# A change to a kernel

A Trainium2 kernel in Tile. Each change is traced through the code before it is run; then its result is given, and at the end why.

## The inputs

From the reference program:

~~~python
D_MODEL = 1024
BATCH = 1
SEQ = 512
DEPTH = 1
ROPE_THETA = 500000.0
EPS = 1e-6
Q_BLOCK = 128
D_FF = 2816
MLA_HEADS = 8
MLA_Q_RANK = 256
MLA_KV_RANK = 128
MLA_NOPE = 64
MLA_ROPE = 32
MLA_V = 64
MLA_WIDTH = MLA_HEADS * MLA_V
DIFF_HEADS = 4
DIFF_HEAD_DIM = 64
DIFF_ROT = DIFF_HEAD_DIM // 4
DIFF_WIDTH = DIFF_HEADS * 2 * DIFF_HEAD_DIM
IN_SPLITS = (MLA_Q_RANK, MLA_KV_RANK, MLA_ROPE, DIFF_WIDTH, DIFF_WIDTH, DIFF_WIDTH, D_MODEL, D_MODEL)
IN_COLS = sum(IN_SPLITS)
kernel_name = "hybrid_mla_diffattn_gated_macaron"
_first_inputs = setup_inputs
_narrow_inputs = setup_inputs
~~~

The reference program's inputs, by name, type and shape:

~~~text
x: float32 [1, 512, 1024]
positions: int32 [1, 512]
ffn1_norm: float32 [1, 1024]
ffn1_w_gate: float32 [1, 1024, 2816]
ffn1_w_up: float32 [1, 1024, 2816]
ffn1_w_down: float32 [1, 2816, 1024]
mix_norm: float32 [1, 1024]
w_in: float32 [1, 1024, 4000]
mla_q_norm: float32 [1, 256]
mla_w_uq: float32 [1, 256, 768]
mla_kv_norm: float32 [1, 128]
mla_w_ukv: float32 [1, 128, 1024]
diff_lam_q1: float32 [1, 64]
diff_lam_k1: float32 [1, 64]
diff_lam_q2: float32 [1, 64]
diff_lam_k2: float32 [1, 64]
diff_subln: float32 [1, 128]
w_proj_mla: float32 [1, 512, 1024]
w_proj_diff: float32 [1, 512, 1024]
w_out: float32 [1, 1024, 1024]
ffn2_norm: float32 [1, 1024]
ffn2_w_gate: float32 [1, 1024, 2816]
ffn2_w_up: float32 [1, 1024, 2816]
ffn2_w_down: float32 [1, 2816, 1024]
final_norm: float32 [1024]
~~~

## The kernel

This version passes the check below.

~~~python
import math
from contextlib import ExitStack
import concourse.bass as bass
import concourse.tile as tile
from concourse import mybir
from concourse._compat import with_exitstack
F32 = mybir.dt.float32
F32R = mybir.dt.float32r
I32 = mybir.dt.int32
AF = mybir.ActivationFunctionType
ALU = mybir.AluOpType
AX = mybir.AxisListType
P = 128
T = 512
NB = T // P
DM = 1024
KT = DM // P
FF = 2816
FT = FF // P
EPS = 1e-6
NH = 8
NOPE = 64
ROPE = 32
VD = 64
DH = 4
HD = 64
ROT = 16
MLA_SCALE = (NOPE + ROPE) ** -0.5
DIFF_SCALE = HD ** -0.5
LAM_INIT = 0.8 - 0.6 * math.exp(-0.3 * 0)
TWO_PI = 2.0 * math.pi
C1 = 6.28125
C2 = TWO_PI - C1
PI_LO = 3.1415925
MAGIC = 12582912.0
RSQRT_MAGIC = float(0x5F3759DF)
BIG = 1e30
BF16 = mybir.dt.bfloat16
EN = mybir.EngineType
WARM = 10
CUT = 448
MLA_LAG = 2
MLA_FILL = (2, 2, 3, 3)
DIFF_FILL = 3
def as_f32(ap):
    return ap.bitcast(F32)
@with_exitstack
def hybrid_layer_kernel(ctx: ExitStack, tc: tile.TileContext, x, positions,
                        ffn1_norm, ffn1_w_gate, ffn1_w_up, ffn1_w_down, mix_norm, w_in,
                        mla_q_norm, mla_w_uq, mla_kv_norm, mla_w_ukv,
                        diff_lam_q1, diff_lam_k1, diff_lam_q2, diff_lam_k2, diff_subln,
                        w_proj_mla, w_proj_diff, w_out,
                        ffn2_norm, ffn2_w_gate, ffn2_w_up, ffn2_w_down, final_norm,
                        rope_const, out):
    nc = tc.nc
    vec, act, pool, pe = nc.vector, nc.scalar, nc.gpsimd, nc.tensor
    const = ctx.enter_context(tc.tile_pool(name="const", bufs=1))
    small = ctx.enter_context(tc.tile_pool(name="small", bufs=4))
    wraw = ctx.enter_context(tc.tile_pool(name="wraw", bufs=2))
    wspl = ctx.enter_context(tc.tile_pool(name="wspl", bufs=3))
    psum = ctx.enter_context(tc.tile_pool(name="psum", bufs=2, space=bass.MemoryType.PSUM))
    BANKS = dict(gb=2, sc=3, tp=2, pv=1)
    def bank(tag="gb"):
        return psum.tile([P, T], F32, name="bank_" + tag, tag=tag, bufs=BANKS[tag])
    ident = const.tile([P, P], F32, name="ident")
    pool.memset(ident, 1.0)
    pool.affine_select(out=ident, in_=ident, compare_op=ALU.is_equal, fill=0.0, base=0,
                       pattern=[[-1, P]], channel_multiplier=1)
    ones = const.tile([P, 1], F32, name="ones")
    pool.memset(ones, 1.0)
    cmask = const.tile([P, T], F32, name="cmask")
    pool.memset(cmask, 0.0)
    pool.affine_select(out=cmask[:, T - P:T], in_=cmask[:, T - P:T], compare_op=ALU.is_ge, fill=-BIG,
                       base=0, pattern=[[-1, P]], channel_multiplier=1)
    def load(view, eng=None):
        _, a, b = view.shape
        t = wraw.tile([P, a, b], F32, name="raw", tag="raw")
        (eng or nc.sync).dma_start(out=t, in_=view)
        return t
    def split(src, eng=None):
        shape = list(src.shape)
        hi = wspl.tile(shape, F32R, name="whi", tag="whi")
        lo = wspl.tile(shape, F32R, name="wlo", tag="wlo")
        act.copy(hi, src)
        (eng or vec).tensor_tensor(out=lo, in0=src, in1=as_f32(hi), op=ALU.subtract)
        return hi, lo
    def kview(w, c0, c1):
        return w[0].rearrange("(a p) n -> p a n", p=P)[:, :, c0:c1]
    def mm3(ps, wh, wl, xh, xl, start, stop):
        pe.matmul(ps, wl, xh, start=start, stop=False)
        pe.matmul(ps, wh, xh, start=False, stop=False)
        pe.matmul(ps, wh, xl, start=False, stop=stop)
    def gemm(ps, whl, sel, xs):
        wh, wl = whl
        n = len(xs)
        for k, (xh, xl) in enumerate(xs):
            mm3(ps, sel(wh, k), sel(wl, k), xh, xl, k == 0, k == n - 1)
    def gemm_steps(ps, whl, sel, xs):
        wh, wl = whl
        n = len(xs)
        for k, (xh, xl) in enumerate(xs):
            mm3(ps, sel(wh, k), sel(wl, k), xh, xl, k == 0, k == n - 1)
            if k < n - 1:
                yield
    def kcols(w, k):
        return w[:, k, :]
    gain_groups = (((ffn1_norm, "ffn1", 8),),
                   ((mix_norm, "mix", 8), (ffn2_norm, "ffn2", 8), (mla_q_norm, "q", 2), (mla_kv_norm, "kv", 1),
                    (diff_subln, "sub", 1)))
    gains = {}
    def load_gains(where, group, eng):
        rows = sum(n for _, _, n in group)
        grow = where.tile([rows, P], F32, name="grow", tag=f"grow{rows}")
        r0 = 0
        for ap, name, n in group:
            eng.dma_start(out=grow[r0:r0 + n, :], in_=ap.rearrange("o (a p) -> (o a) p", p=P))
            r0 += n
        return grow
    def turn_gains(group, grow):
        rows = grow.shape[0]
        gc = const.tile([P, rows], F32, name="gc", tag=f"gc{rows}")
        ps = bank("pv")
        pe.transpose(ps[:, 0:rows], grow, ident[0:rows, 0:rows])
        vec.tensor_copy(gc, ps[:, 0:rows])
        r0 = 0
        for _, name, n in group:
            gains[name] = gc[:, r0:r0 + n]
            r0 += n
    def gain(name, k):
        return gains[name][:, k:k + 1]
    def rsqrt_cols(ssq, inv_n, n, name):
        v = small.tile([P, n], F32, name="rs_v")
        vec.tensor_scalar(out=v, in0=ssq, scalar1=inv_n, scalar2=EPS, op0=ALU.mult, op1=ALU.add)
        i = small.tile([P, n], I32, name="rs_i")
        vec.tensor_scalar(out=i, in0=v.bitcast(I32), scalar1=1, scalar2=None, op0=ALU.logical_shift_right)
        y = small.tile([P, n], F32, name=name, tag="rs_y")
        vec.tensor_scalar(out=y.bitcast(I32), in0=i, scalar1=-1.0, scalar2=RSQRT_MAGIC,
                          op0=ALU.mult, op1=ALU.add)
        h = small.tile([P, n], F32, name="rs_h")
        vec.tensor_scalar(out=h, in0=v, scalar1=-0.5, scalar2=None, op0=ALU.mult)
        for _ in range(3):
            t = small.tile([P, n], F32, name="rs_t")
            vec.tensor_tensor(out=t, in0=y, in1=y, op=ALU.mult)
            vec.tensor_tensor(out=t, in0=t, in1=h, op=ALU.mult)
            vec.scalar_tensor_tensor(out=y, in0=t, scalar=1.5, in1=y, op0=ALU.add, op1=ALU.mult)
        return y
    def bcast_cols(r):
        ps = bank("sc")
        for tb in range(NB):
            pe.matmul(ps[:, tb * P:(tb + 1) * P], r[:, tb:tb + 1].broadcast_to([P, P]), ident,
                      start=True, stop=True)
        return ps
    def ssq_cols(sq):
        ps = bank("sc")
        for tb in range(NB):
            pe.matmul(ps[:, tb:tb + 1], sq[:, tb * P:(tb + 1) * P], ones, start=True, stop=True)
        return ps[:, 0:NB]
    Rb = const.tile([P, T], F32, name="Rb")
    dram = ctx.enter_context(tc.tile_pool(name="dram", bufs=1, space=bass.MemoryType.DRAM))
    x1d = dram.tile([KT, P, T], F32, name="x1d")
    xg_stack = ExitStack()
    xgp = xg_stack.enter_context(tc.tile_pool(name="xgp", bufs=KT))
    ffn1_stack = ExitStack()
    xpool = ffn1_stack.enter_context(tc.tile_pool(name="xpool", bufs=1))
    work = ffn1_stack.enter_context(tc.tile_pool(name="work", bufs=2))
    xt = [xpool.tile([P, T], F32, name=f"xt{k}") for k in range(KT)]
    def gain_split(src, gain):
        xh = xgp.tile([P, T], F32R, name="xh", tag="xh")
        xl = xgp.tile([P, T], F32R, name="xl", tag="xl")
        act.activation(xh, src, AF.Copy, scale=gain)
        vec.scalar_tensor_tensor(out=xl, in0=src, scalar=gain, in1=as_f32(xh), op0=ALU.mult, op1=ALU.subtract)
        return xh, xl
    def set_R(r):
        ps = bcast_cols(r)
        vec.tensor_copy(Rb, ps)
    tbl = ExitStack()
    tcs = tbl.enter_context(tc.tile_pool(name="tcs", bufs=1, side="right"))
    tbl_a = ExitStack()
    tqk = tbl_a.enter_context(tc.tile_pool(name="tqk", bufs=1, side="right"))
    with tc.tile_pool(name="xnat", bufs=1) as xnp:
        xn = xnp.tile([P, NB, DM], F32, name="xn")
        xv = x[0].rearrange("(b p) d -> p b d", p=P)
        grow1 = load_gains(xnp, gain_groups[0], act)
        grow2 = load_gains(xnp, gain_groups[1], pool)
        early = []
        for c in range(4):
            cs = slice(c * 256, (c + 1) * 256)
            nc.sync.dma_start(out=xn[:, :, cs], in_=xv[:, :, cs])
            if c == 0:
                early.append(load(kview(ffn1_w_gate, 0, P)))
        early.append(load(kview(ffn1_w_up, 0, P)))
        warm = xnp.tile([P, T], BF16, name="warm")
        vec.memset(warm, 0.0)
        with tc.manual_schedule(engines={EN.PE, EN.Activation, EN.DVE}):
            ps_first = [bank(), bank()]
            first_w = [[xnp.tile([P, KT, P], F32R, name=f"first_{n}{j}") for n in ("hi", "lo")] for j in range(2)]
            xg = []
            tps = {}
            def turn(*ks):
                for k in ks:
                    ps = tps[k] = bank(("sc", "tp", "sc", "tp", "sc", "pv", "sc", "tp")[k])
                    for tb in range(NB):
                        pe.transpose(ps[:, tb * P:(tb + 1) * P], xn[:, tb, k * P:(k + 1) * P], ident)
            def first_gemm(j, *ks):
                wh, wl = first_w[j]
                for k in ks:
                    mm3(ps_first[j], wh[:, k, :], wl[:, k, :], xg[k][0], xg[k][1], k == 0, k == KT - 1)
            def split_x(*ks):
                for k in ks:
                    xg.append(gain_split(tps[k], gain("ffn1", k)))
            def split_w(j, halves=(0, 1)):
                wh, wl = first_w[j]
                for h in halves:
                    ks = slice(4 * h, 4 * h + 4)
                    act.copy(wh[:, ks, :], early[j][:, ks, :])
                    vec.tensor_tensor(out=wl[:, ks, :], in0=early[j][:, ks, :], in1=as_f32(wh[:, ks, :]),
                                      op=ALU.subtract)
            def keep_x(*ks):
                for k in ks:
                    act.copy(xt[k], tps[k])
            for _ in range(WARM):
                pe.matmul(ps_first[1], warm[:, 0:P], warm, start=True, stop=True)
            turn(0, 1)
            turn_gains(gain_groups[0], grow1)
            turn(2, 3)
            split_w(0, (0,))
            split_x(0, 1)
            split_w(0, (1,))
            first_gemm(0, 0, 1)
            split_x(2, 3)
            keep_x(0, 1)
            turn(4, 5)
            first_gemm(0, 2, 3)
            split_x(4, 5)
            keep_x(2, 3)
            split_w(1)
            turn(6, 7)
            first_gemm(0, 4, 5)
            split_x(6, 7)
            first_gemm(1, 0, 1, 2, 3)
            keep_x(4, 5, 6, 7)
            first_gemm(0, 6, 7)
            first_gemm(1, 4, 5, 6, 7)
            ssq = small.tile([P, NB], F32, name="ssq0")
            for tb in range(NB):
                junk = xnp.tile([P, DM], F32, name="junk", tag=f"junk{tb % 2}")
                if tb % 2:
                    act.activation(junk, xn[:, tb, :], AF.Square, accum_out=ssq[:, tb:tb + 1])
                else:
                    vec.tensor_tensor_reduce(out=junk, in0=xn[:, tb, :], in1=xn[:, tb, :], scale=1.0, scalar=0.0,
                                             op0=ALU.mult, op1=ALU.add, accum_out=ssq[:, tb:tb + 1])
            turn_gains(gain_groups[1], grow2)
        r0 = rsqrt_cols(ssq, 1.0 / DM, NB, "r0")
        subg = const.tile([P, 1], F32, name="subg")
        vec.tensor_scalar(out=subg, in0=gain("sub", 0), scalar1=1.0 - LAM_INIT, scalar2=None, op0=ALU.mult)
    def sumsq_add(work, acc, k, src):
        if k == 0:
            vec.tensor_tensor(out=acc, in0=src, in1=src, op=ALU.mult)
        else:
            sq = work.tile([P, T], F32, name="sq", tag="sq")
            act.activation(sq, src, AF.Square)
            vec.tensor_tensor(out=acc, in0=acc, in1=sq, op=ALU.add)
    def ffn_up(work, hp, w_gate, w_up, xg, r, first=None, extra=None):
        hs = []
        def finish(ps_g, ps_u):
            g = work.tile([P, T], F32, name="g", tag="g")
            u = work.tile([P, T], F32, name="u", tag="u")
            vec.tensor_tensor(out=g, in0=ps_g, in1=Rb, op=ALU.mult)
            act.activation(g, g, AF.Silu)
            vec.tensor_tensor(out=u, in0=ps_u, in1=Rb, op=ALU.mult)
            vec.scalar_tensor_tensor(out=g, in0=g, scalar=0.5, in1=u, op0=ALU.mult, op1=ALU.mult)
            hh = hp.tile([P, T], F32R, name="hh", tag="hh")
            hl = hp.tile([P, T], F32R, name="hl", tag="hl")
            act.copy(hh, g)
            vec.tensor_tensor(out=hl, in0=g, in1=as_f32(hh), op=ALU.subtract)
            hs.append((hh, hl))
        f = 0 if first is None else 1
        while f < FT:
            if extra is not None:
                extra(f)
            n = 1 if f % 2 else 2
            raw_g = load(kview(w_gate, f * P, (f + n) * P))
            raw_u = load(kview(w_up, f * P, (f + n) * P))
            for s in range(n):
                ps_g, ps_u = (bank("tp"), bank("sc")) if (f + s) % 2 else (bank(), bank())
                gemm(ps_g, split(raw_g[:, :, s * P:(s + 1) * P]), kcols, xg)
                if r is not None:
                    set_R(r)
                    r = None
                gemm(ps_u, split(raw_u[:, :, s * P:(s + 1) * P]), kcols, xg)
                if first is not None:
                    finish(*first)
                    first = None
                finish(ps_g, ps_u)
            f += n
        return hs
    rc = const.tile([P, 20], F32, name="rc")
    pool.dma_start(out=rc, in_=rope_const)
    tables = [(tqk if j < 3 else tcs).tile([P, T], F32, name=f"table{j}") for j in range(5)]
    t_even, t_odd, t_kr, t_cos, t_sin = tables
    def rope_table(f):
        j = f // 2 - 2
        if f % 2 or not 0 <= j < 5:
            return
        c = rc[:, 4 * j:4 * j + 4]
        t = tables[j]
        pos = work.tile([P, T], I32, name="pos", tag="sq")
        pool.dma_start(out=pos, in_=positions[0].partition_broadcast(P))
        a = work.tile([P, T], F32, name="ang", tag="g")
        kk = work.tile([P, T], F32, name="kk", tag="u")
        vec.tensor_copy(a, pos)
        vec.tensor_scalar(out=a, in0=a, scalar1=c[:, 0:1], scalar2=None, op0=ALU.mult)
        vec.tensor_scalar(out=kk, in0=a, scalar1=c[:, 1:2], scalar2=1.0 / TWO_PI, op0=ALU.add, op1=ALU.mult)
        vec.tensor_scalar(out=kk, in0=kk, scalar1=MAGIC, scalar2=None, op0=ALU.add)
        vec.tensor_scalar(out=kk, in0=kk, scalar1=MAGIC, scalar2=None, op0=ALU.subtract)
        vec.scalar_tensor_tensor(out=a, in0=kk, scalar=-C1, in1=a, op0=ALU.mult, op1=ALU.add)
        vec.scalar_tensor_tensor(out=a, in0=kk, scalar=-C2, in1=a, op0=ALU.mult, op1=ALU.add)
        vec.tensor_scalar(out=a, in0=a, scalar1=c[:, 1:2], scalar2=PI_LO, op0=ALU.add, op1=ALU.min)
        vec.tensor_scalar(out=a, in0=a, scalar1=-PI_LO, scalar2=None, op0=ALU.max)
        act.activation(t, a, AF.Sin)
        vec.tensor_scalar(out=t, in0=t, scalar1=c[:, 2:3], scalar2=c[:, 3:4], op0=ALU.mult, op1=ALU.add)
    with tc.tile_pool(name="h1", bufs=FT) as hp:
        hs = ffn_up(work, hp, ffn1_w_gate, ffn1_w_up, xg, r0, ps_first, rope_table)
        xg = []
        acc = work.tile([P, T], F32, name="acc", tag="u")
        wd = ffn1_w_down[0].rearrange("(a p) n -> p a n", p=P)
        for n2 in range(KT // 2):
            pss = [bank(), bank()]
            for f0, f1 in ((0, 8), (8, 16), (16, 22)):
                raw = load(wd[:, f0:f1, n2 * 256:(n2 + 1) * 256])
                for s in range(2):
                    wh, wl = split(raw[:, :, s * P:(s + 1) * P])
                    for f in range(f0, f1):
                        mm3(pss[s], wh[:, f - f0, :], wl[:, f - f0, :], hs[f][0], hs[f][1], f == 0, f == FT - 1)
            for s in range(2):
                k = n2 * 2 + s
                vec.tensor_tensor(out=xt[k], in0=xt[k], in1=pss[s], op=ALU.add)
                pool.dma_start(out=x1d[k], in_=xt[k])
                xg.append(gain_split(xt[k], gain("mix", k)))
                sumsq_add(work, acc, k, xt[k])
    r1 = rsqrt_cols(ssq_cols(acc), 1.0 / DM, NB, "r1")
    r1c = const.tile([P, NB], F32, name="r1c")
    vec.tensor_copy(r1c, r1)
    ffn1_stack.close()
    off = dict(cq=0, ckv=256, kr=384, dq=416, dk=928, dv=1440, gm=1952, gd=2976)
    mix = ExitStack()
    ymp = mix.enter_context(tc.tile_pool(name="ymp", bufs=NH // 2))
    ep = mix.enter_context(tc.tile_pool(name="ep", bufs=3))
    zp = mix.enter_context(tc.tile_pool(name="zp", bufs=2))
    qad = dram.tile([DH, 4, 64, T], F32, name="qad")
    kad = dram.tile([DH, 4, 64, T], F32, name="kad")
    kld = dram.tile([DH, P, T], F32, name="kld")
    gd_ = {nm: dram.tile([KT, P, T], F32, name=f"{nm}_d") for nm in ("gm", "gd")}
    dvd = dram.tile([P, DH, NB, 2, P], F32, name="dvd")
    mla = ExitStack()
    ml = mla.enter_context(tc.tile_pool(name="ml", bufs=1))
    lat = ExitStack()
    lt = lat.enter_context(tc.tile_pool(name="lt", bufs=1))
    tmp_stack = ExitStack()
    tp = tmp_stack.enter_context(tc.tile_pool(name="tp", bufs=1))
    def lat_norm(pss, gname, inv_n, name):
        hls = []
        sqa = ep.tile([P, T], F32, name="lsq", tag="e")
        for j, ps in enumerate(pss):
            z = ep.tile([P, T], F32, name="z", tag="e")
            vec.tensor_tensor(out=z, in0=ps, in1=Rb, op=ALU.mult)
            zh = lt.tile([P, T], F32R, name=f"{name}h{j}")
            zl = lt.tile([P, T], F32R, name=f"{name}l{j}")
            g = gain(gname, j)
            act.activation(zh, z, AF.Copy, scale=g)
            vec.scalar_tensor_tensor(out=zl, in0=z, scalar=g, in1=as_f32(zh), op0=ALU.mult, op1=ALU.subtract)
            hls.append((zh, zl))
            if j == 0:
                act.activation(sqa, z, AF.Square)
            else:
                act.activation(z, z, AF.Square)
                vec.tensor_tensor(out=sqa, in0=sqa, in1=z, op=ALU.add)
        return hls, rsqrt_cols(ssq_cols(sqa), inv_n, NB, f"r_{name}")
    raw = load(kview(w_in, 0, 256))
    ps_cq = [bank(), bank()]
    gemm(ps_cq[0], split(raw[:, :, 0:P]), kcols, xg)
    gemm(ps_cq[1], split(raw[:, :, P:2 * P]), kcols, xg)
    set_R(r1)
    raw = load(kview(w_in, 256, 416))
    ps_ckv = bank("tp")
    gemm(ps_ckv, split(raw[:, :, 0:P]), kcols, xg)
    cq, rq = lat_norm(ps_cq, "q", 1.0 / 256, "cq")
    wkr = tp.tile([P, KT, P], F32R, name="wkr")
    for d, s0, s1 in ((0, 0, 32), (32, 16, 32), (48, 0, 16)):
        n = s1 - s0
        src = raw[:, :, P + s0:P + s1]
        act.copy(wkr[:, :, d:d + n], src)
        vec.tensor_tensor(out=wkr[:, :, 64 + d:64 + d + n], in0=src, in1=as_f32(wkr[:, :, d:d + n]),
                          op=ALU.subtract)
    ps_k = bank("tp")
    for k in range(KT):
        pe.matmul(ps_k, wkr[:, k, :], xg[k][0], start=(k == 0), stop=False)
        pe.matmul(ps_k, wkr[:, k, :], xg[k][1], start=False, stop=(k == KT - 1))
    rq_ps = bcast_cols(rq)
    ckv, rkv = lat_norm([ps_ckv], "kv", 1.0 / 128, "ckv")
    ch, cl = ckv[0]
    for t in (t_even, t_odd):
        vec.tensor_tensor(out=t, in0=t, in1=rq_ps, op=ALU.mult)
    for t in (t_kr, t_cos, t_sin):
        vec.tensor_tensor(out=t, in0=t, in1=Rb, op=ALU.mult)
    rep = tp.tile([P, P], F32, name="rep")
    vec.tensor_copy(rep[:, 0:32], ident[:, 0:32])
    for j in range(1, 4):
        vec.tensor_tensor(out=rep[:, 0:32], in0=rep[:, 0:32], in1=ident[:, 32 * j:32 * j + 32], op=ALU.add)
    for j in range(1, 4):
        vec.tensor_copy(rep[:, 32 * j:32 * j + 32], rep[:, 0:32])
    krt = tp.tile([P, T], F32, name="krt")
    vec.tensor_tensor(out=krt, in0=ps_k, in1=t_kr, op=ALU.mult)
    ps_kr = bank("sc")
    pe.matmul(ps_kr, rep, krt, start=True, stop=True)
    kt_h = [ml.tile([P, T], F32R, name=f"kth{o}") for o in range(2)]
    kt_l = [ml.tile([P, T], F32R, name=f"ktl{o}") for o in range(2)]
    for o in range(2):
        rows = slice(64, 128) if o == 0 else slice(0, 64)
        act.copy(kt_h[o][rows, :], ps_kr[rows, :])
        vec.tensor_tensor(out=kt_l[o][rows, :], in0=ps_kr[rows, :], in1=as_f32(kt_h[o][rows, :]), op=ALU.subtract)
    pss = [bank(t) for t in ("gb", "gb", "tp", "pv")]
    dvv = w_in[0].rearrange("(a p) n -> p a n", p=P)[:, :, off["dv"]:off["dv"] + 512]
    for k4 in range(2):
        raw = load(dvv[:, 4 * k4:4 * k4 + 4, :])
        for k2 in range(2):
            wh, wl = split(raw[:, 2 * k2:2 * k2 + 2, :])
            for kk in range(2):
                k = 4 * k4 + 2 * k2 + kk
                for tb in range(NB):
                    ts = slice(tb * P, (tb + 1) * P)
                    xh, xl = xg[k][0][:, ts], xg[k][1][:, ts]
                    pe.matmul(pss[tb], xh, wl[:, kk, :], start=(k == 0), stop=False)
                    pe.matmul(pss[tb], xh, wh[:, kk, :], start=False, stop=False)
                    pe.matmul(pss[tb], xl, wh[:, kk, :], start=False, stop=(k == KT - 1))
    rkvb = lt.tile([P, T], F32, name="rkvb")
    vec.tensor_copy(rkvb, bcast_cols(rkv))
    lamv = tp.tile([P, 4, HD], F32, name="lamv")
    for j, ap in enumerate((diff_lam_q1, diff_lam_k1, diff_lam_q2, diff_lam_k2)):
        pool.dma_start(out=lamv[:, j, :], in_=ap[0].partition_broadcast(P))
    nlam = const.tile([P, 1], F32, name="nlam")
    lsum = small.tile([P, 2], F32, name="lsum")
    for j in range(2):
        lj = small.tile([P, HD], F32, name="lj", bufs=1)
        vec.tensor_tensor(out=lj, in0=lamv[:, 2 * j, :], in1=lamv[:, 2 * j + 1, :], op=ALU.mult)
        vec.tensor_reduce(out=lsum[:, j:j + 1], in_=lj, axis=AX.X, op=ALU.add)
    act.activation(lsum, lsum, AF.Exp)
    vec.tensor_tensor(out=nlam, in0=lsum[:, 0:1], in1=lsum[:, 1:2], op=ALU.subtract)
    vec.tensor_scalar(out=nlam, in0=nlam, scalar1=-1.0, scalar2=-LAM_INIT, op0=ALU.mult, op1=ALU.add)
    for tb in range(NB):
        vh = zp.tile([P, T], F32R, name="vh", tag="zh")
        vl = zp.tile([P, T], F32R, name="vl", tag="zl")
        act.activation(vh, pss[tb], AF.Copy, scale=r1c[:, tb:tb + 1])
        vec.scalar_tensor_tensor(out=vl, in0=pss[tb], scalar=r1c[:, tb:tb + 1], in1=as_f32(vh),
                                 op0=ALU.mult, op1=ALU.subtract)
        nc.sync.dma_start(out=dvd[:, :, tb, 0, :], in_=as_f32(vh).rearrange("p (h c) -> p h c", c=P))
        nc.sync.dma_start(out=dvd[:, :, tb, 1, :], in_=as_f32(vl).rearrange("p (h c) -> p h c", c=P))
    tmp_stack.close()
    rawq = wraw.tile([P, 2, NH, NOPE + ROPE], F32, name="rawq", tag="raw")
    nc.sync.dma_start(out=rawq, in_=mla_w_uq[0].rearrange("(a p) (h c) -> p a h c", p=P, c=NOPE + ROPE))
    uqh = [wspl.tile([P, NH, P], F32R, name="whi", tag="whi") for _ in range(2)]
    uql = [wspl.tile([P, NH, P], F32R, name="wlo", tag="wlo") for _ in range(2)]
    even = ((0, 0, 96), (96, 80, 96), (112, 64, 80))
    odd = ((64, 0, 64), (32, 64, 96), (0, 80, 96), (16, 64, 80))
    for a in range(2):
        for o, cs in ((0, even), (1, odd)):
            for d, s0, s1 in cs:
                dh = uqh[a][:, o::2, d:d + s1 - s0]
                src = rawq[:, a, o::2, s0:s1]
                act.copy(dh, src)
                vec.tensor_tensor(out=uql[a][:, o::2, d:d + s1 - s0], in0=src, in1=as_f32(dh), op=ALU.subtract)
    qf = []
    for h in range(NH):
        ps = bank(("gb", "sc")[h % 2])
        for a in range(2):
            mm3(ps, uqh[a][:, h, :], uql[a][:, h, :], cq[a][0], cq[a][1], a == 0, a == 1)
        q = ml.tile([P, T], F32, name=f"qf{h}")
        vec.tensor_tensor(out=q, in0=ps, in1=(t_even, t_odd)[h % 2], op=ALU.mult)
        qf.append(q)
    rawkv = wraw.tile([P, NH, P], F32, name="rawkv", tag="raw")
    nc.sync.dma_start(out=rawkv, in_=mla_w_ukv[0].rearrange("p (h c) -> p h c", c=P))
    kvh = wspl.tile([P, 2, NH, NOPE], F32R, name="whi", tag="whi")
    kvl = wspl.tile([P, 2, NH, NOPE], F32R, name="wlo", tag="wlo")
    src = rawkv.rearrange("p h (g c) -> p g h c", g=2)
    act.copy(kvh, src)
    vec.tensor_tensor(out=kvl, in0=src, in1=as_f32(kvh), op=ALU.subtract)
    kf = []
    for pr in range(NH // 2):
        ps = bank(("gb", "sc")[pr % 2])
        sel = slice(2 * pr, 2 * pr + 2)
        mm3(ps, kvh[:, 0, sel, :].rearrange("p h c -> p (h c)"), kvl[:, 0, sel, :].rearrange("p h c -> p (h c)"),
            ch, cl, True, True)
        k = ml.tile([P, T], F32, name=f"kf{pr}")
        vec.tensor_tensor(out=k, in0=ps, in1=rkvb, op=ALU.mult)
        kf.append(k)
    vt = ml.tile([P, NB, NH // 2, 2, P], F32R, name="vt")
    for tb in range(NB):
        ps = bank(("tp", "tp", "pv", "gb")[tb])
        ts = slice(tb * P, (tb + 1) * P)
        pe.matmul(ps, ch[:, ts], kvl[:, 1], start=True, stop=False)
        pe.matmul(ps, ch[:, ts], kvh[:, 1], start=False, stop=False)
        pe.matmul(ps, cl[:, ts], kvh[:, 1], start=False, stop=True)
        pv = ps.rearrange("p (a o c) -> p a o c", o=2, c=VD)
        for o in range(2):
            hi = vt[:, tb, :, o, o * 64:o * 64 + 64]
            lo = vt[:, tb, :, o, 64 - o * 64:128 - o * 64]
            act.activation(hi, pv[:, :, o, :], AF.Copy, scale=rkv[:, tb:tb + 1])
            vec.scalar_tensor_tensor(out=lo, in0=pv[:, :, o, :], scalar=rkv[:, tb:tb + 1], in1=as_f32(hi),
                                     op0=ALU.mult, op1=ALU.subtract)
    lat.close()
    tbl_a.close()
    def softmax_block(ps, i, scale, nmax, den):
        n = (i + 1) * P
        e = ep.tile([P, T], F32, name="e", tag="e")
        vec.tensor_tensor_reduce(out=ps[:, 0:n], in0=ps[:, 0:n], in1=cmask[:, T - n:T], op0=ALU.add, op1=ALU.min,
                                 scale=-scale, scalar=3e38, accum_out=nmax)
        act.activation(e[:, 0:n], ps[:, 0:n], AF.Exp, bias=nmax, scale=-1.0, accum_out=den)
        return e
    def make_gates(nm, n2):
        raw = load(kview(w_in, off[nm] + n2 * 256, off[nm] + (n2 + 1) * 256))
        for s in range(2):
            yield
            ps = bank()
            yield from gemm_steps(ps, split(raw[:, :, s * P:(s + 1) * P], pool if nm == "gm" else vec), kcols, xg)
            g = zp.tile([P, T], F32, name="gate", tag="z")
            vec.tensor_tensor(out=g, in0=ps, in1=Rb, op=ALU.mult)
            act.activation(g, g, AF.Tanh, scale=0.5)
            nc.sync.dma_start(out=gd_[nm][n2 * 2 + s], in_=g)
    sws = [zp.tile([P, T], F32, name=f"sw{j}", bufs=1) for j in range(2)]
    for t in sws:
        pool.memset(t, 0.0)
    def diff_qk(h):
        for j, nm in enumerate(("dq", "dk")):
            yield
            raw = load(kview(w_in, off[nm] + h * P, off[nm] + (h + 1) * P))
            ps = bank()
            yield from gemm_steps(ps, split(raw), kcols, xg)
            zr = zp.tile([P, T], F32, name="zr", bufs=1)
            act.copy(zr, ps)
            sw = sws[j]
            for r in (0, 64):
                nc.sync.dma_start(out=sw[r:r + 8, :], in_=zr[r + 8:r + 16, :])
                nc.sync.dma_start(out=sw[r + 8:r + 16, :], in_=zr[r:r + 8, :])
            z = zp.tile([P, T], F32, name="z")
            vec.tensor_tensor(out=z, in0=ps, in1=t_cos, op=ALU.mult)
            vec.tensor_tensor(out=sw, in0=sw, in1=t_sin, op=ALU.mult)
            vec.tensor_tensor(out=z, in0=z, in1=sw, op=ALU.add)
            zh = zp.tile([P, T], F32R, name="zh", tag="zh")
            zl = zp.tile([P, T], F32R, name="zl", tag="zl")
            act.copy(zh, z)
            vec.tensor_tensor(out=zl, in0=z, in1=as_f32(zh), op=ALU.subtract)
            hi = [as_f32(zh[64 * u:64 * u + 64, :]) for u in range(2)]
            if nm == "dq":
                for u in range(2):
                    nc.sync.dma_start(out=qad[h, 3 * u], in_=hi[u])
                nc.sync.dma_start(out=qad[h, 1:3].rearrange("s r t -> (s r) t"), in_=as_f32(zl))
            else:
                for u in range(4):
                    nc.sync.dma_start(out=kad[h, u], in_=hi[u // 2])
                nc.sync.dma_start(out=kld[h], in_=as_f32(zl))
    jobs = [diff_qk(0), make_gates("gm", 0), diff_qk(1), make_gates("gm", 1), make_gates("gm", 2), make_gates("gm", 3)]
    stream = (u for job in jobs for u in job)
    def fill(n=1):
        for _ in range(n):
            if next(stream, "end") == "end":
                return
    ptp = mla.enter_context(tc.tile_pool(name="ptp", bufs=2))
    ym = []
    qhl, pts, yfs = {}, {}, {}
    def mla_prepare(h):
        pr, o = divmod(h, 2)
        rows = slice(o * 64, o * 64 + 64)
        act.copy(kt_h[o][rows, :], kf[pr][rows, :])
        vec.tensor_tensor(out=kt_l[o][rows, :], in0=kf[pr][rows, :], in1=as_f32(kt_h[o][rows, :]), op=ALU.subtract)
        qh = ptp.tile([P, T], F32R, name="qh", tag="qh")
        ql = ptp.tile([P, T], F32R, name="ql", tag="ql")
        act.copy(qh, qf[h])
        vec.tensor_tensor(out=ql, in0=qf[h], in1=as_f32(qh), op=ALU.subtract)
        qhl[h] = qh, ql
    def mla_scores(h, i):
        o = h % 2
        qh, ql = qhl[h]
        n = (i + 1) * P
        qs = slice(i * P, (i + 1) * P)
        ps = bank("sc")
        mm3(ps[:, 0:n], qh[:, qs], ql[:, qs], kt_h[o][:, 0:n], kt_l[o][:, 0:n], True, True)
        st = small.tile([P, 3], F32, name="st", tag="st", bufs=8)
        e = softmax_block(ps, i, MLA_SCALE, st[:, 0:1], st[:, 1:2])
        vec.reciprocal(st[:, 2:3], st[:, 1:2])
        vec.tensor_scalar(out=e[:, 0:n], in0=e[:, 0:n], scalar1=st[:, 2:3], scalar2=None, op0=ALU.mult)
        return e
    def mla_turn(h, i, e):
        if i == 0:
            pts[h] = [ptp.tile([P, 13, P], F32R, name=n, tag=n) for n in ("pth", "ptl")]
        pth, ptl = pts[h]
        ps = bank("tp")
        for j in range(i + 1):
            pe.transpose(ps[:, j * P:(j + 1) * P], e[:, j * P:(j + 1) * P], ident)
        pv = ps[:, 0:(i + 1) * P].rearrange("p (j c) -> p j c", c=P)
        blocks = slice(i, i + 3 * i + 1, 3)
        act.copy(pth[:, blocks, :], pv)
        vec.tensor_tensor(out=ptl[:, blocks, :], in0=pv, in1=as_f32(pth[:, blocks, :]), op=ALU.subtract)
    def mla_values(h):
        pr, o = divmod(h, 2)
        pth, ptl = pts.pop(h)
        if o == 0:
            yfs[pr] = ptp.tile([P, T], F32, name="yf", tag="yf", bufs=1)
        yf = yfs[pr]
        ps = bank("pv")
        for j in range(NB):
            qs = slice(j * P, T)
            ks = slice(4 * j, 3 * j + NB)
            pe.matmul(ps[:, qs], vt[:, j, pr, o, :], pth[:, ks, :], start=(j == 0), stop=False)
            pe.matmul(ps[:, qs], vt[:, j, pr, o, :], ptl[:, ks, :], start=False, stop=(j == NB - 1))
        hi, lo = slice(o * 64, o * 64 + 64), slice(64 - o * 64, 128 - o * 64)
        act.copy(yf[hi, :], ps[lo, :])
        vec.tensor_tensor(out=yf[hi, :], in0=ps[hi, :], in1=yf[hi, :], op=ALU.add)
        if o:
            yh = ymp.tile([P, T], F32R, name="ymh", tag="ymh")
            yl = ymp.tile([P, T], F32R, name="yml", tag="yml")
            act.copy(yh, yf)
            vec.tensor_tensor(out=yl, in0=yf, in1=as_f32(yh), op=ALU.subtract)
            ym.append((yh, yl))
    steps = [(h, i) for h in range(NH) for i in range(NB)]
    mla_prepare(0)
    es = {}
    for k in range(len(steps) + MLA_LAG + 2):
        if k < len(steps):
            h, i = steps[k]
            es[k] = mla_scores(h, i)
            if i == 1 and h + 1 < NH:
                mla_prepare(h + 1)
        b = k - MLA_LAG
        if 0 <= b < len(steps):
            mla_turn(*steps[b], es.pop(b))
        c = b - 1
        if c >= 0 and c % NB == NB - 1 and c < len(steps):
            mla_values(c // NB)
        fill(MLA_FILL[k % 4])
    mla.close()
    fill(1000)
    gp = mix.enter_context(tc.tile_pool(name="gp", bufs=1))
    df_stack = ExitStack()
    df = df_stack.enter_context(tc.tile_pool(name="df", bufs=2))
    yd = []
    jobs = [diff_qk(2), make_gates("gd", 0), diff_qk(3), make_gates("gd", 1), make_gates("gd", 2), make_gates("gd", 3)]
    stream = (u for job in jobs for u in job)
    heads = {}
    def diff_load(h):
        qa = df.tile([P, 2, T], F32R, name="qa")
        ka = df.tile([P, 2, T], F32R, name="ka")
        kl = df.tile([P, T], F32R, name="kl")
        dv = df.tile([P, NB, 2 * P], F32R, name="dv")
        act.dma_start(out=as_f32(qa), in_=qad[h].rearrange("(s a) r t -> (a r) s t", s=2))
        act.dma_start(out=as_f32(ka), in_=kad[h].rearrange("(s a) r t -> (a r) s t", s=2))
        act.dma_start(out=as_f32(kl), in_=kld[h])
        act.dma_start(out=as_f32(dv), in_=dvd[:, h].rearrange("p b u c -> p b (u c)"))
        heads[h] = qa, ka, kl, dv, df.tile([P, NB, P], F32, name="o4"), small.tile([P, 8, NB], F32, name="hst", bufs=2)
    def diff_scores(h, i):
        qa, ka, kl, _, _, hst = heads[h]
        n = (i + 1) * P
        qs = slice(i * P, (i + 1) * P)
        es = []
        for s in range(2):
            rs = slice(s * 64, s * 64 + 64)
            ps = bank("sc")
            pe.matmul(ps[:, 0:n], qa[:, s, qs], ka[:, s, 0:n], start=True, stop=False)
            pe.matmul(ps[:, 0:n], qa[rs, s, qs], kl[rs, 0:n], start=False, stop=True)
            es.append(softmax_block(ps, i, DIFF_SCALE, hst[:, s, i:i + 1], hst[:, 2 + s, i:i + 1]))
            fill(DIFF_FILL)
        e1, e2 = es
        c = hst[:, 4, i:i + 1]
        vec.reciprocal(c, hst[:, 3, i:i + 1])
        vec.tensor_scalar(out=c, in0=c, scalar1=hst[:, 2, i:i + 1], scalar2=nlam, op0=ALU.mult, op1=ALU.mult)
        vec.scalar_tensor_tensor(out=e1[:, 0:n], in0=e2[:, 0:n], scalar=c, in1=e1[:, 0:n], op0=ALU.mult, op1=ALU.add)
        return e1
    def diff_turn(i, e):
        n = (i + 1) * P
        pt = [df.tile([P, T], F32R, name=f"pt{s}") for s in range(2)]
        ps = bank("tp")
        for j in range(i + 1):
            pe.transpose(ps[:, j * P:(j + 1) * P], e[:, j * P:(j + 1) * P], ident)
        act.copy(pt[0][:, 0:n], ps[:, 0:n])
        vec.tensor_tensor(out=pt[1][:, 0:n], in0=ps[:, 0:n], in1=as_f32(pt[0][:, 0:n]), op=ALU.subtract)
        return pt
    def diff_values(h, i, pt):
        _, _, _, dv, o4, hst = heads[h]
        ps = bank("pv")
        for j in range(i + 1):
            for s in range(2):
                pe.matmul(ps[:, 0:2 * P], pt[s][:, j * P:(j + 1) * P], dv[:, j, :],
                          start=(j == 0 and s == 0), stop=(j == i and s == 1))
        o = o4[:, i, :]
        act.copy(o, ps[:, P:2 * P])
        vec.tensor_tensor(out=o, in0=ps[:, 0:P], in1=o, op=ALU.add)
        osq = df.tile([P, P], F32, name="osq")
        act.activation(osq, o, AF.Square, accum_out=hst[:, 5, i:i + 1])
    def diff_finish(h):
        _, _, _, _, o4, hst = heads.pop(h)
        r1_ = hst[:, 6, :]
        vec.reciprocal(r1_, hst[:, 2, :])
        vec.tensor_tensor(out=hst[:, 7, :], in0=r1_, in1=r1_, op=ALU.mult)
        vec.tensor_tensor(out=hst[:, 7, :], in0=hst[:, 7, :], in1=hst[:, 5, :], op=ALU.mult)
        rn = rsqrt_cols(hst[:, 7, :], 1.0 / (2 * HD), NB, "r_o")
        vec.tensor_tensor(out=rn, in0=rn, in1=r1_, op=ALU.mult)
        for i in range(NB):
            vec.tensor_scalar(out=o4[:, i, :], in0=o4[:, i, :], scalar1=rn[:, i:i + 1], scalar2=None, op0=ALU.mult)
        return o4
    def diff_out(h, o4):
        yps = bank("tp")
        for i in range(NB):
            pe.transpose(yps[:, i * P:(i + 1) * P], o4[:, i, :], ident)
        yh = gp.tile([P, T], F32R, name=f"ydh{h}")
        yl = gp.tile([P, T], F32R, name=f"ydl{h}")
        act.activation(yh, yps, AF.Copy, scale=subg)
        vec.scalar_tensor_tensor(out=yl, in0=yps, scalar=subg, in1=as_f32(yh), op0=ALU.mult, op1=ALU.subtract)
        yd.append((yh, yl))
    diff_load(0)
    steps = [(h, i) for h in range(DH) for i in range(NB)]
    pend = {}
    for k in range(len(steps) + 7):
        if k < len(steps):
            h, i = steps[k]
            if i == 1 and h + 1 < DH:
                diff_load(h + 1)
            pend["e", k] = diff_scores(h, i)
        if 0 <= k - 1 < len(steps):
            pend["pt", k - 1] = diff_turn(steps[k - 1][1], pend.pop(("e", k - 1)))
        if 0 <= k - 2 < len(steps):
            diff_values(*steps[k - 2], pend.pop(("pt", k - 2)))
        h, i = divmod(k - 3, NB)
        if i == NB - 1 and 0 <= h < DH:
            pend["o", h] = diff_finish(h)
        h, i = divmod(k - 6, NB)
        if i == NB - 1 and 0 <= h < DH:
            diff_out(h, pend.pop(("o", h)))
    fill(1000)
    sums = [gp.tile([P, T], F32, name=f"sum{n}") for n in range(KT)]
    def project(wp, ys, nm, n2):
        raw = load(kview(wp, n2 * 256, (n2 + 1) * 256))
        for s in range(2):
            ps = bank()
            gemm(ps, split(raw[:, :, s * P:(s + 1) * P]), kcols, ys)
            n = n2 * 2 + s
            g = gp.tile([P, T], F32, name="gate", bufs=3)
            act.dma_start(out=g, in_=gd_[nm][n])
            if nm == "gm":
                vec.scalar_tensor_tensor(out=sums[n], in0=g, scalar=1.0, in1=ps, op0=ALU.add, op1=ALU.mult)
            else:
                vec.scalar_tensor_tensor(out=g, in0=g, scalar=1.0, in1=ps, op0=ALU.add, op1=ALU.mult)
                vec.tensor_tensor(out=sums[n], in0=sums[n], in1=g, op=ALU.add)
    for n2 in range(KT // 2):
        project(w_proj_mla, ym, "gm", n2)
    df_stack.close()
    tbl.close()
    mg = []
    mgs = ExitStack()
    x2p = ctx.enter_context(tc.tile_pool(name="x2p", bufs=1, side="right"))
    x2n = x2p.tile([P, NB, DM], F32, name="x2n")
    mgp = mgs.enter_context(tc.tile_pool(name="mgp", bufs=KT, side="right"))
    for n2 in range(KT // 2):
        project(w_proj_diff, yd, "gd", n2)
        for n in (2 * n2, 2 * n2 + 1):
            g = sums[n]
            mh = mgp.tile([P, T], F32R, name="mh")
            ml_ = mgp.tile([P, T], F32R, name="ml")
            act.copy(mh, g)
            vec.tensor_tensor(out=ml_, in0=g, in1=as_f32(mh), op=ALU.subtract)
            mg.append((mh, ml_))
    mix.close()
    xr = mgs.enter_context(tc.tile_pool(name="xr", bufs=3))
    acc = xr.tile([P, T], F32, name="acc2", bufs=1)
    xg = []
    def turn_x2(k, xk):
        ps = bank("tp")
        for tb in range(NB):
            pe.transpose(ps[:, tb * P:(tb + 1) * P], xk[:, tb * P:(tb + 1) * P], ident)
        act.copy(x2n[:, :, k * P:(k + 1) * P], ps.rearrange("p (b c) -> p b c", c=P))
    last = None
    for n2 in range(KT // 2):
        raw = load(kview(w_out, n2 * 256, (n2 + 1) * 256))
        for s in range(2):
            k = n2 * 2 + s
            xk = xr.tile([P, T], F32, name="xk")
            act.dma_start(out=xk, in_=x1d[k])
            ps = bank()
            gemm(ps, split(raw[:, :, s * P:(s + 1) * P]), kcols, mg)
            if last:
                turn_x2(*last)
            vec.scalar_tensor_tensor(out=xk, in0=ps, scalar=0.5, in1=xk, op0=ALU.mult, op1=ALU.add)
            xg.append(gain_split(xk, gain("ffn2", k)))
            sumsq_add(xr, acc, k, xk)
            last = k, xk
    r2 = rsqrt_cols(ssq_cols(acc), 1.0 / DM, NB, "r2")
    turn_x2(*last)
    mgs.close()
    hp = ctx.enter_context(tc.tile_pool(name="h2", bufs=FT, side="right"))
    wk = ExitStack()
    hs = ffn_up(wk.enter_context(tc.tile_pool(name="work2", bufs=2)), hp, ffn2_w_gate, ffn2_w_up, xg, r2)
    wk.close()
    xg_stack.close()
    fin = ctx.enter_context(tc.tile_pool(name="fin", bufs=1))
    gfin = fin.tile([P, DM], F32, name="gfin")
    pool.dma_start(out=gfin, in_=final_norm.partition_broadcast(P))
    wd = ffn2_w_down[0].rearrange("(a p) n -> p a n", p=P)
    pss = [[bank(a), bank(b)] for a, b in (("sc", "sc"), ("sc", "tp"), ("tp", "pv"), ("gb", "gb"))]
    def down(tb, f, wh, wl, c0, c1):
        hh, hl = hs[f]
        ts, cs = slice(tb * P, (tb + 1) * P), slice(c0, c1)
        ps = pss[tb][c0 // T][:, c0 % T:(c1 - 1) % T + 1]
        first = f == 0 and c0 % T == 0
        pe.matmul(ps, hh[:, ts], wl[:, cs], start=first, stop=False)
        pe.matmul(ps, hh[:, ts], wh[:, cs], start=False, stop=False)
        pe.matmul(ps, hl[:, ts], wh[:, cs], start=False, stop=(f == FT - 1))
    NLAST = 4
    last = []
    for f2 in range(FT // 2):
        raw = load(wd[:, 2 * f2:2 * f2 + 2, :])
        for s in range(2):
            f = 2 * f2 + s
            if f < FT - NLAST:
                wh, wl = split(raw[:, s, :])
                for tb in range(NB):
                    down(tb, f, wh, wl, 0, T)
                    down(tb, f, wh, wl, T, DM)
            else:
                wh = fin.tile([P, DM], F32R, name=f"lwh{f}")
                wl = fin.tile([P, DM], F32R, name=f"lwl{f}")
                act.copy(wh, raw[:, s, :])
                vec.tensor_tensor(out=wl, in0=raw[:, s, :], in1=as_f32(wh), op=ALU.subtract)
                last.append((f, wh, wl))
    gx = fin.tile([P, DM], F32, name="gx")
    eps = fin.tile([P, 1], F32, name="eps")
    pool.memset(eps, EPS)
    for tb in range(NB):
        xo = x2n[:, tb, :]
        end = tb == NB - 1
        m0, m1, v, hv, sd, y, t = [fin.tile([P, 1], F32, name=f"fs{j}", bufs=2) for j in range(7)]
        for j, m in enumerate((m0, m1)):
            cs = slice(j * T, (j + 1) * T)
            for f, wh, wl in last:
                down(tb, f, wh, wl, j * T, (j + 1) * T)
            vec.tensor_tensor(out=xo[:, cs], in0=xo[:, cs], in1=pss[tb][j], op=ALU.add)
            junk = fin.tile([P, T], F32, name="junk", bufs=2)
            act.activation(junk, xo[:, cs], AF.Square, accum_out=m)
            if end:
                (pool if j else vec).tensor_tensor(out=gx[:, cs], in0=xo[:, cs], in1=gfin[:, cs], op=ALU.mult)
            if j == 0:
                act.activation(m0, m0, AF.Identity, scale=1.0 / DM, bias=eps)
        act.activation(sd, m1, AF.Sqrt, scale=1.0 / DM, bias=m0)
        vec.tensor_scalar(out=v, in0=m1, scalar1=1.0 / DM, scalar2=m0, op0=ALU.mult, op1=ALU.add)
        vec.reciprocal(y, sd)
        vec.tensor_scalar(out=hv, in0=v, scalar1=-0.5, scalar2=None, op0=ALU.mult)
        vec.tensor_scalar(out=t, in0=y, scalar1=y, scalar2=hv, op0=ALU.mult, op1=ALU.mult)
        vec.tensor_scalar(out=y, in0=t, scalar1=1.5, scalar2=y, op0=ALU.add, op1=ALU.mult)
        rows = slice(tb * P, (tb + 1) * P)
        if end:
            act.activation(xo[:, 0:CUT], gx[:, 0:CUT], AF.Copy, scale=y)
            vec.tensor_scalar(out=xo[:, CUT:], in0=gx[:, CUT:], scalar1=y, scalar2=None, op0=ALU.mult)
            act.dma_start(out=out[0, rows, 0:CUT], in_=xo[:, 0:CUT])
            nc.sync.dma_start(out=out[0, rows, CUT:], in_=xo[:, CUT:])
        else:
            act.activation(xo, xo, AF.Copy, scale=y)
            pool.tensor_tensor(out=xo, in0=xo, in1=gfin, op=ALU.mult)
            nc.sync.dma_start(out=out[0, rows, :], in_=xo)
_INS = ['x', 'positions', 'ffn1_norm', 'ffn1_w_gate', 'ffn1_w_up', 'ffn1_w_down', 'mix_norm', 'w_in',
        'mla_q_norm', 'mla_w_uq', 'mla_kv_norm', 'mla_w_ukv', 'diff_lam_q1', 'diff_lam_k1', 'diff_lam_q2',
        'diff_lam_k2', 'diff_subln', 'w_proj_mla', 'w_proj_diff', 'w_out', 'ffn2_norm', 'ffn2_w_gate',
        'ffn2_w_up', 'ffn2_w_down', 'final_norm']
_OUTS = [((1, T, DM), 'float32')]
def _rope_const():
    import numpy as np
    def freqs(rot):
        return np.power(5e5, -2.0 * np.arange(rot // 2) / rot)
    def rows(kinds):
        c = np.zeros((P, 4), np.float64)
        c[:, 3] = 0.0
        for p, (kind, f) in enumerate(kinds):
            if kind == "one":
                c[p] = (0, 0, 0, 1)
            elif kind == "zero":
                c[p] = (0, 0, 0, 0)
            elif kind == "cos":
                c[p] = (f, math.pi / 2, 1, 0)
            else:
                c[p] = (f, 0, 1, 0)
        return c
    f32_, f16_ = freqs(ROPE), freqs(ROT)
    one = [("one", 0)]
    cos32 = [("cos", f) for f in f32_] * 2
    sin32 = [("sin", -f) for f in f32_] + [("sin", f) for f in f32_]
    dcos = [("cos", f) for f in f16_] * 2 + one * (HD - ROT)
    dsin = [("sin", -f) for f in f16_] + [("sin", f) for f in f16_] + [("zero", 0)] * (HD - ROT)
    ts = (one * 64 + cos32 + sin32, sin32 + cos32 + one * 64, (cos32 + sin32) * 2, dcos * 2, dsin * 2)
    return np.ascontiguousarray(np.concatenate([rows(t) for t in ts], axis=1).astype(np.float32))
def kernel(**inputs):
    import numpy as _np
    import concourse.bacc as _bacc
    import concourse.tile as _tile
    from concourse.bass_utils import run_bass_kernel_spmd as _run
    nc = _bacc.Bacc("TRN2", target_bir_lowering=False, num_devices=1)
    arrays, args = {}, []
    feeds = [(n, _np.ascontiguousarray(inputs[n])) for n in _INS] + [("rope_const", _rope_const())]
    for name, a in feeds:
        arrays[f"in_{name}_dram"] = a
        args.append(nc.dram_tensor(f"in_{name}_dram", a.shape, mybir.dt.from_np(a.dtype), kind="ExternalInput").ap())
    for i, (shape, dtype) in enumerate(_OUTS):
        dt = mybir.dt.from_np(_np.dtype(dtype))
        args.append(nc.dram_tensor(f"out_{i}_dram", shape, dt, kind="ExternalOutput").ap())
    with _tile.TileContext(nc) as tc:
        hybrid_layer_kernel(tc, *args)
    r = _run(nc, [arrays], core_ids=[0])
    return r.results[0]["out_0_dram"]
~~~

## The check

Each version is built for the chip and then run in the instruction-level simulator with its race detector on. The run must end, and the outputs must be finite and agree with the reference within bounds. A version can fail by a data race, a semaphore race, a deadlock, NaN or inf, wrong values, a read of memory that it has not written, or a refusal by the build. The simulator fills memory that was never written with NaN and refuses most reads of bytes that still belong to an earlier tile. Tile gives a tile its slot at its first write; tiles of one tag take their slots in the order in which the code first writes them, while other ready work may be reordered; a deadlock over slots is found when the kernel is built. The race detector takes semaphore waits and drains, with what follows from them, as order. Queue order serves between TensorE's matmuls and transposes, except in the row-tile case below; on another engine it does not order a compute instruction's write after an earlier compute instruction's read, whatever the distance. It also counts as data races, when nothing orders them, two engines on one PSUM bank and 32-partition quadrant, reads included; two matmuls from different row tiles of one tiling mode into one bank and quadrant; and two Pool instructions in which different Q7 cores both read or both write the same 16 partitions, the cores being counted from each operand's start partition. A wait on an engine's compute instruction covers its earlier compute instructions. Most reads of SBUF or PSUM bytes last written under another tensor's name are refused, padding included.

## Change 1, to the kernel above

~~~diff
--- before.py
+++ after.py
@@ -37,11 +37,11 @@
 BIG = 1e30
 BF16 = mybir.dt.bfloat16
 EN = mybir.EngineType
-WARM = 10
+WARM = 8
 CUT = 448
-MLA_LAG = 2
+MLA_LAG = 3
 MLA_FILL = (2, 2, 3, 3)
-DIFF_FILL = 3
+DIFF_FILL = (2, 3, 3, 4)
 def as_f32(ap):
     return ap.bitcast(F32)
 @with_exitstack
@@ -529,6 +529,7 @@
     sws = [zp.tile([P, T], F32, name=f"sw{j}", bufs=1) for j in range(2)]
     for t in sws:
         pool.memset(t, 0.0)
+    spilled = set()
     def diff_qk(h):
         for j, nm in enumerate(("dq", "dk")):
             yield
@@ -558,6 +559,7 @@
                 for u in range(4):
                     nc.sync.dma_start(out=kad[h, u], in_=hi[u // 2])
                 nc.sync.dma_start(out=kld[h], in_=as_f32(zl))
+        spilled.add(h)
     jobs = [diff_qk(0), make_gates("gm", 0), diff_qk(1), make_gates("gm", 1), make_gates("gm", 2), make_gates("gm", 3)]
     stream = (u for job in jobs for u in job)
     def fill(n=1):
@@ -647,6 +649,8 @@
     stream = (u for job in jobs for u in job)
     heads = {}
     def diff_load(h):
+        while h not in spilled:
+            fill()
         qa = df.tile([P, 2, T], F32R, name="qa")
         ka = df.tile([P, 2, T], F32R, name="ka")
         kl = df.tile([P, T], F32R, name="kl")
@@ -667,7 +671,7 @@
             pe.matmul(ps[:, 0:n], qa[:, s, qs], ka[:, s, 0:n], start=True, stop=False)
             pe.matmul(ps[:, 0:n], qa[rs, s, qs], kl[rs, 0:n], start=False, stop=True)
             es.append(softmax_block(ps, i, DIFF_SCALE, hst[:, s, i:i + 1], hst[:, 2 + s, i:i + 1]))
-            fill(DIFF_FILL)
+            fill(DIFF_FILL[i])
         e1, e2 = es
         c = hst[:, 4, i:i + 1]
         vec.reciprocal(c, hst[:, 3, i:i + 1])
~~~

### Trace

1. Hunks in order.
- `WARM` 10 to 8: fewer warm-up matmuls into `ps_first[1]` (tag gb).
- `MLA_LAG` 2 to 3: `mla_turn` and `mla_values` move one step later; touches tag "e" of `ep` (bufs=3), PSUM tags sc, tp, pv, tags pth/ptl, and the loop length.
- `DIFF_FILL` 3 to the tuple (2, 3, 3, 4).
- `spilled = set()`, `spilled.add(h)` at the end of `diff_qk`: trace-time bookkeeping only.
- `diff_load`: `while h not in spilled: fill()` before reading `qad`, `kad`, `kld`.
- `diff_scores`: `fill(DIFF_FILL[i])`, i in 0..3.

2. `WARM`. Each warm matmul has `start=True, stop=True`; `first_gemm(1, 0, ...)` opens with `k == 0` as start and overwrites the whole bank. Eight or ten makes no difference to the values.

3. `MLA_LAG`, life of an `e` tile. It is created in `softmax_block`: `e = ep.tile([P, T], F32, name="e", tag="e")`, pool `tc.tile_pool(name="ep", bufs=3)`. First write: `act.activation(e[:, 0:n], ps[:, 0:n], AF.Exp, ...)` on ScalarE. Last read: `pe.transpose(ps[:, j * P:(j + 1) * P], e[:, ...], ident)` in `mla_turn`.
In the loop body `es[k] = mla_scores(h, i)` comes before `mla_turn(*steps[b], es.pop(b))` with `b = k - MLA_LAG`.
- Lag 2: k=2 creates e2, then turns e0. Three tiles live in code order, equal to bufs.
- Lag 3: k=0,1,2 create e0, e1, e2 with b<0. k=3 creates e3, then turns e0. Four tiles live in code order against three slots. The same at k=17 (e14..e17) and k=31 (e28..e31).

4. Does the fourth tile deadlock? e3 needs the slot of e0, freed when the transposes of turn(0) finish. This loop is outside the `manual_schedule` block, so ready work may be reordered; first writes within a tag keep code order. What does turn(0) need?
- e0 finished: `vec.reciprocal` and `vec.tensor_scalar` of scores(0); they depend on Exp(0) alone.
- `bank("tp")`, two slots. Tp tiles are written in the order turn(0), turn(1), ...; earlier tp tiles (the `vt` loop) are drained by instructions with no tie to e3. The fill jobs use `bank()`, tag gb.
- The transposes depend on neither Exp(3) nor the matmuls of scores(3).
So turn(0)'s transposes are ready while Exp(3) waits for a slot, and they free it.

5. General step k. Exp(k) waits on the transposes of turn(k-3). These need a tp slot, freed by `act.copy(pth[:, blocks, :], pv)` and the subtract of turn(k-5). Those need pth/ptl slots (bufs=2): head h's tiles need `mla_values(h-2)` done, which needs turns of head h-2 and the single pv bank, freed by values(h-3). `yf` (bufs=1) is freed by the `yh`/`yl` writes; `ymp` holds 4 pairs for 4 pairs. Every edge points to a smaller step, none to Exp(k) or later.
Sc banks (3): scores(k) holds its bank until Exp(k); scores(k+3) waits on it, again a backward edge. `st` has bufs=8 and dies inside scores. `mla_prepare(h+1)` at i==1 overwrites `kt_h[o]` rows of the other parity, last read by scores of h-1; its place is unchanged. With reordering the lag merely degrades to about 2, and no cycle forms.

6. Loop bounds. k runs 0..36. b=k-3 reaches 31 at k=34; c=b-1 reaches 31 at k=35, giving `mla_values(7)`. values(0) comes at k=7 (c=3), after turn(0,3) at k=6. turn(2,0) at k=11 creates the third pth tile after values(0) at k=7, so two live. All 32 turns and 8 values are traced.

7. Fill during MLA. 37 steps instead of 36 give one more fill; `fill(1000)` drains the rest. When drained, each generator runs past its last yield, so `spilled` is {0, 1} before `diff_load(0)`.

8. Second stream. `diff_qk` has 2×(1+7)=16 yields, `make_gates` likewise 16. diff_qk(2) completes on call 17; make_gates yields calls 17..32; diff_qk(3) yields 33..48 and completes on call 49. New fills per head: 2×(2+3+3+4)=24.
- `diff_load(2)` at k=5: 24+4=28 calls, at least 17.
- `diff_load(3)` at k=9: 48+4=52 calls, at least 49.
The `while` never spins, and would end if it did, since both jobs are in the stream. Stores to `qad[h]`, `kad[h]`, `kld[h]` are traced before the loads, so Tile sees write before read. `fill` looks up `stream` at call time and gets the rebound generator. In `diff_scores` e1, e2 and the pending e still make three.

9. Weighing. No new operand, shape or pool space appears. The one risk is the fourth live `e` tile: the Exp of step k waiting for a slot of tag "e". It is closed by the transposes in `mla_turn`, `ps = bank("tp")` onward, which depend only on earlier steps and can be scheduled ahead of that Exp. No cycle was found in the dependencies. The version should pass.

Verdict before the run: it passes the check (chance of passing: 80 in 100).

### Result

The version passed the check.

## Why change 1 passed

A near version produced NaN or inf:

~~~text
NonfiniteError: kad_2662 has 131072 nan elements, 100%
~~~

From that version to this one:

~~~diff
--- before.py
+++ after.py
@@ -42,5 +42,5 @@
 MLA_LAG = 3
 MLA_FILL = (2, 2, 3, 3)
-DIFF_FILL = (2, 2, 3, 4)
+DIFF_FILL = (2, 3, 3, 4)
 def as_f32(ap):
     return ap.bitcast(F32)
@@ -530,4 +530,5 @@
     for t in sws:
         pool.memset(t, 0.0)
+    spilled = set()
     def diff_qk(h):
         for j, nm in enumerate(("dq", "dk")):
@@ -559,4 +560,5 @@
                     nc.sync.dma_start(out=kad[h, u], in_=hi[u // 2])
                 nc.sync.dma_start(out=kld[h], in_=as_f32(zl))
+        spilled.add(h)
     jobs = [diff_qk(0), make_gates("gm", 0), diff_qk(1), make_gates("gm", 1), make_gates("gm", 2), make_gates("gm", 3)]
     stream = (u for job in jobs for u in job)
@@ -648,4 +650,6 @@
     heads = {}
     def diff_load(h):
+        while h not in spilled:
+            fill()
         qa = df.tile([P, 2, T], F32R, name="qa")
         ka = df.tile([P, 2, T], F32R, name="ka")
~~~

The tight place is `diff_load(3)` at k=9, which reads `kad[h]` from DRAM. The rule comes from the code: `diff_qk` is a generator, and its stores are traced only when `fill` has advanced it far enough. A load traced earlier reads unwritten memory.

Each job yields 16 times. `diff_qk(2)` ends on call 17, `make_gates("gd", 0)` yields on calls 17 to 32, and `diff_qk(3)` yields on calls 33 to 48. Its `qad` stores come on call 41, its `kad` and `kld` stores on call 49.

With `DIFF_FILL = (2, 3, 3, 4)` a head makes 24 calls, so k=9 is reached after 24+24+4 = 52. The kernel before the change had 9×6 = 54.

The near version, with (2, 2, 3, 4) and no guard, makes 22+22+4 = 48 calls, one short. The `qa` load is served, and the next load, of `kad[h]`, meets NaN. The message fits: 131072 is 4×64×512, one head's slice, likely head 3.

`while h not in spilled: fill()` would supply the missing call (not run with that tuple). Here it never spins, so the count of 52 is what holds.

The fourth `e` tile under `MLA_LAG = 3` forms no cycle, since `mla_turn` depends only on earlier steps. The pass is from the simulator; a chip was not run.

The trace in hindsight. Step 8 decided it: its counts of 17, 49, 28 and 52 recount correctly, and 52 against 49 is the margin that the near version lost. Step 9 ranked the fourth `e` tile as the main risk and left this margin of three calls out of its weighing. Steps 4 and 5 rested on ready transposes being scheduled ahead of an Exp that waits for a slot. The result settles that doubt for this kernel: it built and ran with `MLA_LAG = 3`, as did the near version up to its NaN.

To carry over. When a change alters how often a generator of background work is advanced, count the calls made before each load of data that the generator spills, and compare with the call on which its last store is traced: one past its last yield.
